# A change to a kernel

A Trainium2 kernel in Tile. Each change is traced through the code before it is run; then its result is given, and at the end why.

## The inputs

From the reference program:

~~~python
D_MODEL = 1024
BATCH = 1
SEQ = 2048
DEPTH = 2
N_A_LAYERS = DEPTH // 2
N_B_LAYERS = DEPTH - N_A_LAYERS
SSM_EXPAND = 2
D_INNER = SSM_EXPAND * D_MODEL
SSM_HEAD_DIM = 64
SSM_HEADS = D_INNER // SSM_HEAD_DIM
SSM_GROUPS = 4
SSM_STATE = 128
CONV_WIDTH = 4
CHUNK = 256
CONV_DIM = D_INNER + 2 * SSM_GROUPS * SSM_STATE
SSM_IN_DIM = D_INNER + CONV_DIM + SSM_HEADS
MLA_HEADS = 16
QK_NOPE = 64
QK_ROPE = 32
V_HEAD = 64
Q_LORA = 384
KV_LORA = 256
ROPE_BASE = 10000.0
Q_BLOCK = 128
MLA_IN_DIM = Q_LORA + MLA_HEADS * V_HEAD
EPS = 1e-6
kernel_name = "yoco_mamba2_mla_hybrid"
~~~

The reference program's inputs, by name, type and shape:

~~~text
x: float32 [1, 2048, 1024]
positions: int32 [1, 2048]
g_pre: float32 [2, 1024]
ssm_w_in: float32 [1, 1024, 5152]
ssm_conv_w: float32 [1, 4, 3072]
ssm_conv_b: float32 [1, 3072]
ssm_dt_bias: float32 [1, 32]
ssm_A_log: float32 [1, 32]
ssm_D: float32 [1, 32]
ssm_g_out: float32 [1, 2048]
ssm_w_out: float32 [1, 2048, 1024]
kv_g_in: float32 [1024]
kv_w_down: float32 [1024, 288]
kv_g_latent: float32 [256]
kv_w_up: float32 [256, 2048]
mla_w_in: float32 [1, 1024, 1408]
mla_g_q: float32 [1, 384]
mla_w_uq: float32 [1, 384, 1536]
mla_w_out: float32 [1, 1024, 1024]
g_final: float32 [1024]
~~~

## The kernel

This version passes the check below. Parts that the changes do not touch are left out, as marked.

~~~python
from contextlib import ExitStack
from itertools import zip_longest
import numpy as np
import concourse.bass as bass
import concourse.tile as tile
from concourse import mybir
from concourse._compat import with_exitstack
F32 = mybir.dt.float32
F32R = mybir.dt.float32r
BF16 = mybir.dt.bfloat16
F16 = mybir.dt.float16
I32 = mybir.dt.int32
AF = mybir.ActivationFunctionType
ALU = mybir.AluOpType
AX = mybir.AxisListType
PSUM = bass.MemoryType.PSUM
DRAM = bass.MemoryType.DRAM
P = 128
T = 2048
D = 1024
DI = 2048
G = 4
H = 32
NH = 16
EPS = 1e-6
TB = 512
NB = T // TB
KD = D // P
NEG = -1.0e30
WRAW = 3
# ... lines 31 to 50 stand in the diff
INV = [
    1.0, 0.5623413324356079, 0.3162277638912201, 0.17782793939113617,
    0.10000000149011612, 0.05623413249850273, 0.03162277489900589, 0.017782794311642647,
    0.009999999776482582, 0.005623413249850273, 0.003162277629598975, 0.0017782794311642647,
    0.0010000000474974513, 0.000562341301701963, 0.0003162277571391314, 0.00017782794020604342,
]
PACKED = (("ident", P), ("triu", P), ("mask", P), ("g0", KD), ("go", 16), ("cw", 96), ("cb", 24),
          ("g1", KD), ("gk", KD), ("gkl", 2), ("gqs", 3), ("inv", 1),
          ("dtb", H), ("ea", H), ("Dsk", H))
PACK = sum(n for _, n in PACKED)
C1, C2, C3 = 6.28125, 1.93500518798828125e-3, 3.01991598196e-7
class Net:
    def __init__(self, tc, a):
        self.tc, self.nc, self.a = tc, tc.nc, a
        self.n = 0
        self.raws, self.turn = ["y", "Xd"], False
    def name(self, s):
        self.n += 1
        return f"{s}_{self.n}"
    def t(self, pool, tag, shape, dt=F32, bufs=None):
        return pool.tile(shape, dt, name=self.name(tag), tag=tag, bufs=bufs)
    def mm3(self, out, l_hi, l_lo, r_hi, r_lo, start, stop):
        mm = self.nc.tensor.matmul
        mm(out, l_hi, r_hi, start=start, stop=False)
        mm(out, l_hi, r_lo, start=False, stop=False)
        mm(out, l_lo, r_hi, start=False, stop=stop)
    def sweep(self, nk, banks, weights, product, evacuate):
        ni, w = len(banks), {}
        order = [(k, i) for i in range(ni) for k in (0, 1)]
        order += [(k, i) for k in range(2, nk - 2) for i in range(ni)]
        order += [(k, i) for i in range(ni) for k in (nk - 2, nk - 1)]
        for n, (k, i) in enumerate(order):
            if k not in w:
                w[k] = weights(k)
            product(banks[i], k, i, w[k], k == 0, k == nk - 1)
            if k == nk - 1:
                evacuate(banks[i], i)
            if n % ni == ni - 1:
                yield
    def split(self, hi, lo, src, scale=None):
        nc = self.nc
        if scale is None:
            nc.scalar.activation(hi, src, AF.Copy)
            nc.vector.tensor_tensor(lo, src, hi.bitcast(F32), ALU.subtract)
        else:
            nc.scalar.activation(hi, src, AF.Copy, scale=scale)
            nc.vector.scalar_tensor_tensor(lo, src, scale, hi.bitcast(F32), ALU.mult, ALU.subtract)
    def pair16(self, hi, lo, src, scale=1.0):
        self.nc.scalar.activation(hi, src, AF.Copy, scale=scale)
        self.nc.vector.scalar_tensor_tensor(lo, src, scale, hi, ALU.mult, ALU.subtract)
    def raw(self, late):
        if not late:
            return self.t(self.wp, "wraw", [P, TB], bufs=WRAW)
        self.raws = self.raws[::-1]
        return self.t(self.sp, self.raws[0], [P, TB], bufs=2)
    def wunit(self, src, n, scale=None, late=False):
        with self.tc.high_priority(AHEAD):
            raw = self.raw(late)
            self.nc.sync.dma_start(raw[:, :n], src)
            if late:
                self.turn = not self.turn
                w = [self.t(self.sp, f"st{2 * self.turn + i}", [P, TB], F32R, bufs=1) for i in range(2)]
# ... lines 113 to 119 left out
        ps = self.t(self.pp, "tr", [P, TB], bufs=4)
# ... lines 121 to 131 left out
    def w_in(self, kind, g, k):
# ... lines 133 to 135 left out
        c0 = (2 - kind) * DI + g * 512
        return w[:, c0:c0 + 512]
    def scan(self, g, kinds, place, hold=False):
        nc = self.nc
        ss = self.t(self.sm, "ss", [P, 3, 4], bufs=2)
        for kind in kinds:
            per = 4 if kind == 0 else 2
            for i in range(KD // per):
                x = place(kind)
                n = D // per
                for j in range(per):
# ... lines 147 to 149 left out
                    if hold:
                        self.held[kind, g, per * i + j] = d
                junk = self.t(self.sp, "yt", [P, D], BF16, bufs=2)
                nc.scalar.activation(junk, x, AF.Square, accum_out=ss[:, kind, i:i + 1])
                yield
            if kind == 0:
                nc.vector.tensor_tensor(ss[:, 0, 0:1], ss[:, 0, 0:1], ss[:, 0, 1:2], ALU.add)
            else:
                nc.vector.tensor_reduce(ss[:, kind, 0:1], ss[:, kind, :], AX.X, ALU.add)
        lo, hi = kinds[0], kinds[-1] + 1
        self.powers(ss[:, lo:hi, 0], hi - lo, self.up[:, g, lo:hi], self.down[:, g, lo:hi])
        nc.vector.tensor_scalar(self.down[:, g, lo:hi], self.down[:, g, lo:hi], self.xdown, None, ALU.mult)
        if hi == 3:
            nc.vector.tensor_scalar(self.half[:, g:g + 1], self.down[:, g, 2:3], 0.5, None, ALU.mult)
        yield
    def wpair(self, b, kind, g, k, w):
        if k in w:
            return w.pop(k)
        nc, n = self.nc, 256 if kind == 0 else 512
        with self.tc.high_priority(AHEAD):
            u = self.t(self.wp, "wsp", [P, 2, 2, n], F16, bufs=WSP)
            d = self.wi_d[kind][g, k // 2]
            if b == 0:
                for j in range(2):
                    raw = self.held.pop((kind, g, k + j), None)
                    if raw is None:
# ... lines 176 to 178 left out
                    self.pair16(u[:, j, 0], u[:, j, 1], raw, self.up[:, g, kind:kind + 1])
# ... lines 180 to 184 left out
    def rsqrt(self, pool, ms, n):
        v = self.nc.vector
        x = self.t(pool, "rsx", [P, 4])[:, :n]
        v.tensor_scalar(x, ms, EPS, None, ALU.add)
# ... lines 189 to 191 left out
        v.tensor_scalar(y.bitcast(I32), b, -1, 0x5F3759DF, ALU.mult, ALU.add)
        for _ in range(3):
# ... lines 194 to 198 left out
            v.scalar_tensor_tensor(y2, q, 1.5, y, ALU.add, ALU.mult)
            y = y2
        return y
    def rows_rms(self, tiles, junk, width):
        nc = self.nc
        ms = self.t(self.sm, "ms", [P, 4])
        for i, (x, j) in enumerate(zip(tiles, junk)):
            nc.scalar.activation(j, x, AF.Square, scale=float(width) ** -0.5,
                                 accum_out=ms[:, i:i + 1])
        return self.rsqrt(self.sm, ms[:, :len(tiles)], len(tiles))
    def transposed(self, tiles, k, tag="tr"):
        ps = self.t(self.pp, tag, [P, TB], bufs=4)
        for i, x in enumerate(tiles):
            self.nc.tensor.transpose(ps[:, i * P:(i + 1) * P], x[:, k * P:(k + 1) * P], self.ident)
        return ps
    def constants(self, cp):
        nc, a = self.nc, self.a
# ... lines 216 to 221 stand in the diff
            at += n
    def layer_constants(self, cp):
        nc, a = self.nc, self.a
        nc.sync.dma_start(self.pack, a["c_pack"])
        wdt = self.t(self.wp, "wraw", [P, TB], bufs=WRAW)[:, :KD * H]
        nc.sync.dma_start(wdt.rearrange("p (k c) -> p k c", k=KD),
                          a["ssm_w_in"][:, DI + 3072:].rearrange("(k p) c -> p k c", p=P))
        self.ones_r = cp.tile([P, P], F32R, name="ones")
        self.ones = self.ones_r.bitcast(F32)
        nc.vector.memset(self.ones, 1.0)
        self.halo = cp.tile([P, 24, 3], F32, name="halo")
        nc.vector.memset(self.halo, 0.0)
# ... lines 234 to 239 stand in the diff
        self.xdown = cp.tile([P, 1], F32, name="xdown")
        self.dtdown = cp.tile([P, 1], F32, name="dtdown")
        ss = self.t(self.sm, "ss", [P, 3, 4], bufs=2)[:, 0, :2]
        junk = self.t(self.sp, "yt", [P, D], BF16, bufs=2)
        nc.scalar.activation(junk[:, :KD], self.g0, AF.Square, accum_out=ss[:, 0:1])
        nc.scalar.activation(junk[:, :KD * H], wdt, AF.Square, accum_out=ss[:, 1:2])
        up, down = (self.t(self.sm, n, [P, 2], bufs=1) for n in ("up0", "down0"))
        self.powers(ss, 2, up, down)
        nc.vector.tensor_scalar(self.xdown, down[:, 0:1], 32.0, None, ALU.mult)
        nc.vector.tensor_scalar(self.dtdown, down[:, 1:2], self.xdown, None, ALU.mult)
        nc.vector.tensor_scalar(self.g0, self.g0, up[:, 0:1], 1.0 / 32, ALU.mult, ALU.mult)
        self.pair16(self.wdt[:, :, 0], self.wdt[:, :, 1], wdt.rearrange("p (k c) -> p k c", k=KD), up[:, 1:2])
        nc.vector.tensor_scalar(self.cw, self.cw, 0.5, None, ALU.mult)
        nc.vector.tensor_scalar(self.cb, self.cb, 0.5, None, ALU.mult)
        nc.vector.tensor_scalar(self.gqs, self.gqs, 96.0 ** -0.5, None, ALU.mult)
# ... lines 255 to 260 stand in the diff
            early = ExitStack()
            self.hh = early.enter_context(tc.tile_pool(name="hh", bufs=8, side="right"))
            self.wp = ctx.enter_context(tc.tile_pool(name="wp", bufs=4))
            self.sp = ctx.enter_context(tc.tile_pool(name="sp", bufs=2))
            cp = ctx.enter_context(tc.tile_pool(name="fc", bufs=1))
            self.fd = ctx.enter_context(tc.tile_pool(name="fd", bufs=2, space=DRAM))
            self.mamba(cp)
            self.mla(early)
    def mamba(self, cp):
        nc = self.nc
        self.state = [None] * G
        self.xn, self.xT, self.dtv, self.conv, self.sz, self.yT, self.rr, self.hs = {}, {}, {}, {}, {}, {}, {}, {}
        items = [(b, g) for b in range(NB) for g in range(G)]
        self.load_x(0, self.a["x"][0:TB])
        self.layer_constants(cp)
        self.held = {}
        first = [self.t(self.sp, "big", [P, D], bufs=2) for _ in range(2)]
        first += [self.t(self.hh, "hs", [P, D], bufs=4) for _ in range(4)]
        first += [self.t(self.sp, "yT", [P, D], bufs=4) for _ in range(4)]
        def later(kind):
            return self.t(self.hh, "hx", [P, D], bufs=4)
        def together(*parts):
            for group in zip_longest(*parts):
                yield
        hold = self.scan(0, (0,), lambda kind: first.pop(0), True)
        rest = self.scan(0, (1, 2), lambda kind: first.pop(0), True)
        ahead = self.scan(1, (0, 1, 2), later)
        for part in (hold, self.prep(0, self.g0), rest, self.steps(0), together(self.xbc(0, 0), ahead),
                     together(self.zgate(0, 0), ahead)):
            for _ in part:
                pass
        for n, (b, g) in enumerate(items):
            parts, total = [], 0
            if n:
                parts.append(self.outp(*items[n - 1]))
                total += 8
            if n + 1 < len(items):
                parts += [self.xbc(*items[n + 1]), self.zgate(*items[n + 1])]
                total += 24
            else:
                parts.append(self.mla_gate(0, 0))
                total += 8
            if b == 0 and g < 2:
                parts.append(self.scan(g + 2, (0, 1, 2), later))
                total += 11
            if g == G - 2 and b + 1 < NB:
                self.load_x(b + 1, self.a["x"][(b + 1) * TB:(b + 2) * TB])
                parts += [self.prep(b + 1, self.g0), self.steps(b + 1)]
                total += 3
            elif g == G - 2:
                self.load_x(NB, self.h_d[0:TB])
                parts += [self.prep(NB), self.value_scale()]
                total += 6
            scan, done, step = self.ssd(b, g), 0, 0
            for part in parts:
                for _ in part:
                    step += 1
                    while done * total < 20 * step and done < 20:
                        next(scan, None)
                        done += 1
            for _ in scan:
                pass
        self.tail = self.outp(*items[-1])
    def value_scale(self):
        nc, v = self.nc, self.nc.vector
        for n in range(2):
            cs = slice(1024 + n * 512, 1536 + n * 512)
            raw = [self.t(self.wp, "wraw", [P, TB], bufs=WRAW) for _ in range(2)]
# ... lines 329 to 331 left out
                nc.scalar.activation(u[:, k], raw[k], AF.Abs, scale=self.gkl[:, k:k + 1])
            yield
            ps = self.t(self.pp, "tr", [P, TB], bufs=4)
            for k in range(2):
                nc.tensor.matmul(ps, self.ones_r, u[:, k], start=k == 0, stop=k == 1)
            x = self.t(self.sp, "cacc", [P, TB], bufs=2)
            v.tensor_scalar(x, ps, TINY, None, ALU.max)
            e = self.t(self.sp, "craw", [P, TB], I32, bufs=3)
            v.tensor_scalar(e, x.bitcast(I32), 23, None, ALU.logical_shift_right)
            f = self.t(self.sp, "cacc", [P, TB], I32, bufs=2)
            v.tensor_scalar(f, e, -1, 264, ALU.mult, ALU.add)
            v.tensor_scalar(f, f, 23, None, ALU.logical_shift_left)
            v.tensor_scalar(e, e, -25, None, ALU.add)
            v.tensor_scalar(e, e, 23, None, ALU.logical_shift_left)
            nc.sync.dma_start(self.us_d[n * 512:(n + 1) * 512], e[0:1, :].bitcast(F32))
            for k in range(2):
                nc.gpsimd.tensor_tensor(raw[k], raw[k], f.bitcast(F32), ALU.mult)
                nc.sync.dma_start(self.wv_d[k * P:(k + 1) * P, n * 512:(n + 1) * 512], raw[k])
            yield
    def load_x(self, b, src, tag="hx"):
        nc = self.nc
        self.xn[b] = xs = [self.t(self.hh, tag, [P, D], bufs=4) for _ in range(4)]
        for i in range(4):
            nc.sync.dma_start(xs[i], src[i * P:(i + 1) * P, :])
        r = self.rows_rms(xs, [self.t(self.sp, "yt", [P, D], BF16, bufs=2) for _ in xs], D)
        parts = 4 if b == 0 else 1
        for c in range(parts):
            for i, x in enumerate(xs):
                v = x[:, c * D // parts:(c + 1) * D // parts]
                if parts > 1 and i == 3:
                    nc.scalar.activation(v, v, AF.Copy, scale=r[:, i:i + 1])
                else:
                    nc.vector.tensor_scalar(v, v, r[:, i:i + 1], None, ALU.mult)
    def prep(self, b, gain=None, tag="tr", each=4):
        xs = self.xn.pop(b)
        self.xT[b] = []
        for k in range(KD):
            ps = self.transposed(xs, k, tag)
            if gain is None:
                u = self.t(self.xq, "xT", [P, 2, TB], F32R, bufs=8)
                self.split(u[:, 0, :], u[:, 1, :], ps)
            else:
                u = self.t(self.xq, "xT", [P, 2, TB], F16, bufs=8)
                self.pair16(u[:, 0, :], u[:, 1, :], ps, gain[:, k:k + 1])
            self.xT[b].append(u)
            if k % each == each - 1:
                yield
    def xbc(self, b, g):
        nc, xT = self.nc, self.xT[b]
        outs = []
        for kind, chans, tag, bufs in ((0, [16 + g, 20 + g], "BC", 4), (1, [4 * g + j for j in range(4)], "xs", 8)):
            banks, made = [self.t(self.pp, "mm", [P, TB], bufs=4) for _ in chans], {}
            def weights(k):
                return self.wpair(b, kind, g, k, made)
            def product(bank, k, i, w, start, stop):
                s = slice(i * P, (i + 1) * P)
                self.mm3(bank, w[0][:, s], w[1][:, s], xT[k][:, 0, :], xT[k][:, 1, :], start, stop)
            def evacuate(bank, i):
# ... lines 390 to 392 left out
                nc.scalar.activation(raw[:, 3:], bank, AF.Copy, scale=self.down[:, g, kind:kind + 1])
                nc.gpsimd.tensor_copy(self.halo[:, ch, :], raw[:, TB:TB + 3])
                acc = self.t(self.sp, "cacc", [P, TB], bufs=2)
                wk = [self.cw[:, 4 * ch + k:4 * ch + k + 1] for k in range(4)]
                nc.scalar.activation(acc, raw[:, 0:TB], AF.Identity, scale=wk[0], bias=self.cb[:, ch:ch + 1])
                for k in range(1, 4):
                    nc.vector.scalar_tensor_tensor(acc, raw[:, k:k + TB], wk[k], acc, ALU.mult, ALU.add)
                o = self.t(self.sp, tag, [P, TB], bufs=bufs)
                nc.scalar.activation(o, acc, AF.Tanh)
                nc.vector.scalar_tensor_tensor(o, o, 1.0, acc, ALU.add, ALU.mult)
                outs.append(o)
            yield from self.sweep(KD, banks, weights, product, evacuate)
        self.conv[b, g] = outs
    def zgate(self, b, g):
        nc, xT = self.nc, self.xT[b]
        banks, out, made = [self.t(self.pp, "mm", [P, TB], bufs=4) for _ in range(4)], [], {}
        def weights(k):
            return self.wpair(b, 2, g, k, made)
        def product(bank, k, i, w, start, stop):
            s = slice(i * P, (i + 1) * P)
# ... lines 413 to 420 left out
    def outp(self, b, g):
# ... lines 422 to 427 left out
        for n in range(2):
            banks = [self.t(self.pp, "mm", [P, TB], bufs=4) for _ in range(4)]
# ... lines 430 to 450 left out
    def steps(self, b):
        nc, v, xT = self.nc, self.nc.vector, self.xT[b]
        ps = self.t(self.pp, "tr", [P, TB], bufs=4)
# ... lines 454 to 460 left out
        ps = self.t(self.pp, "tr", [P, TB], bufs=4)
# ... lines 462 to 464 left out
        both = ps[:, 0:8 * H].rearrange("p (c n h) -> p c n h", c=4, n=2)
# ... lines 466 to 475 left out
        nc.scalar.activation(e, e, AF.Exp, scale=-1.0)
# ... lines 477 to 488 left out
        ps = self.t(self.pp, "tr", [P, TB], bufs=4)
# ... lines 490 to 494 left out
        nc.scalar.activation(ecum, cum, AF.Exp, scale=-1.0)
        nc.scalar.activation(dec, ps[:, P:2 * P], AF.Exp, scale=-1.0)
        v.tensor_tensor(wend, ps[:, P:2 * P], cum, ALU.subtract)
        nc.scalar.activation(wend, wend, AF.Exp, scale=-1.0)
# ... lines 499 to 504 left out
    def ssd(self, b, g):
# ... lines 506 to 521 left out
        for c in range(4):
            s = slice(c * P, (c + 1) * P)
            h0 = c * H + g * 8
            def heads(x):
                return x[:, h0:h0 + 8].unsqueeze(2).to_broadcast([P, 8, 64])
            first = b == 0 and c == 0
            last = b == NB - 1 and c == 3
# ... lines 529 to 571 left out
            if not last:
                pst = self.t(self.pp, "tr", [P, TB], bufs=4)
                self.mm3(pst, Bt[:, 0], Bt[:, 1], Xp[:, 0], Xp[:, 1], True, True)
                if first:
                    st = self.state[g] = self.t(self.sp, f"st{g}", [P, TB], bufs=1)
                    v.tensor_copy(st, pst)
                else:
                    st = self.state[g]
# ... lines 580 to 603 left out
        bufs = {"big": 2, "yT": 4}.get(tag, 1)
        return self.t(self.sp, tag, [P, 2, TB], dt, bufs=bufs)
    def mla(self, early):
# ... lines 607 to 610 left out
        for b in range(NB):
            last = b == NB - 1
# ... lines 613 to 616 left out
            kv = self.mla_kv_down(b, tables)
# ... lines 618 to 677 left out
    def token_gemm(self, xT, w, width, tag):
        banks = [self.t(self.pp, tag, [P, TB], bufs=4) for _ in range(4)]
# ... lines 680 to 704 left out
    def mla_kv_down(self, b, tables):
        nc, a = self.nc, self.a
        banks = self.token_gemm(
# ... lines 708 to 720 left out
    def mla_cq(self, b):
        w_in = self.a["mla_w_in"]
        banks = self.token_gemm(
            self.xT[NB + b],
            lambda k: self.wunit(w_in[k * P:(k + 1) * P, 0:384], 384, self.g1[:, k:k + 1]), 384, "tr")
        nrm, _ = self.latent(banks, 384, 384)
# ... lines 727 to 731 left out
    def mla_gate(self, b, n):
        nc, v, xT, t0, c0 = self.nc, self.nc.vector, self.xT[NB + b], b * TB, 384 + n * 512
        banks = [self.t(self.pp, "mm" if n == 0 else "tr", [P, TB], bufs=4) for _ in range(4)]
        def weights(k):
            return self.wunit(self.a["mla_w_in"][k * P:(k + 1) * P, c0:c0 + 512], 512, self.g1[:, k:k + 1], b + n > 0)
        def product(bank, k, i, w, start, stop):
            s = slice(i * P, (i + 1) * P)
            self.mm3(bank, w[0][:, s], w[1][:, s], xT[k][:, 0, :], xT[k][:, 1, :], start, stop)
        def evacuate(bank, i):
            sz = self.t(self.sp, "xs", [P, TB], bufs=8)
            nc.scalar.activation(sz, bank, AF.Tanh, scale=0.5)
            v.scalar_tensor_tensor(sz, sz, 1.0, bank, ALU.add, ALU.mult)
            r0 = n * 512 + i * P
            (nc.sync if b == NB - 1 else nc.gpsimd).dma_start(self.gate_d[r0:r0 + P, t0:t0 + TB], sz)
        yield from self.sweep(KD, banks, weights, product, evacuate)
    def mla_up(self, b, tables):
        nc, a, cT, t0 = self.nc, self.a, self.cT, b * TB
        def bank(tag):
            return self.t(self.pp, tag, [P, TB], bufs=4)
        def chan(xT, u, i, tag):
            ps, s = bank(tag), slice(i * P, (i + 1) * P)
            for k, x in enumerate(xT):
                self.mm3(ps, u[k][0][:, s], u[k][1][:, s], x[0], x[1], k == 0, k == len(xT) - 1)
# ... lines 755 to 759 left out
        def groups():
            for n in UPS:
                if n < 4:
                    w, c = (a["kv_w_up"], n * 512) if n < 2 else (self.wv_d, (n - 2) * 512)
                    yield n, [self.wunit(w[k * P:(k + 1) * P, c:c + 512], 512) for k in range(2)]
                else:
                    c = (n - 4) * 512
                    yield n, [self.wunit(a["mla_w_uq"][k * P:(k + 1) * P, c:c + 512], 512) for k in range(3)]
        todo = groups()
        ahead = next(todo)
        while ahead:
            (n, w), ahead = ahead, next(todo, None)
            qT = self.qT
            for i in range(2 if n == 6 else 4):
                r0 = n % 2 * 512 + i * P
                if n < 2:
                    out(chan(cT, w, i, "tr"), self.kn_d[r0:r0 + P])
                elif n < 4:
                    ps, s = bank("tr"), slice(i * P, (i + 1) * P)
                    for k in range(2):
                        self.mm3(ps, cT[k][0][:, s], cT[k][1][:, s], *w[k], k == 0, k == 1)
                    u = self.ev(F16).rearrange("p a b -> p (a b)")
                    uv = u.rearrange("p (h s d) -> p h s d", h=8, s=2)
                    self.pair16(uv[:, :, 0, :], uv[:, :, 1, :], ps.rearrange("p (h d) -> p h d", h=8))
                    c0 = (n - 2) * 1024
                    nc.gpsimd.dma_start(self.v_d[t0 + i * P:t0 + (i + 1) * P, c0:c0 + 1024], u)
                elif n < 6:
                    out(chan(qT, w, i, "mm"), self.qn_d[r0:r0 + P])
                else:
                    self.rope(chan(qT, w, i, "mm"), chan(qT, w, i + 2, "mm"), *tables, self.q1_d[i * P:(i + 1) * P],
                              self.q2_d[i * P:(i + 1) * P], P, t0)
                yield
    def open_heads(self):
        self.tail = ExitStack()
# ... lines 794 to 821 stand in the diff
        self.wraw.append(raw)
    def attention(self):
        with ExitStack() as ctx:
# ... lines 825 to 951 stand in the diff
            sp = ctx.enter_context(self.tc.tile_pool(name="bsp", bufs=2, reuse_waits="tile"))
            self.sp = sp
            us = self.t(self.sm, "us", [P, KD])
            nc.sync.dma_start(us, self.us_d.rearrange("(k p) -> p k", p=P))
            W = []
            def weights(k):
                if 2 <= k < 6:
                    W.append(self.t(self.wo, "W", [P, 2, 2, TB], F32R, bufs=4))
                elif k % 2 == 0:
                    pair = self.t(hp, "K", [P, 2, 2, 2, TB], F32R, bufs=2)
                    W.extend((pair[:, 0], pair[:, 1]))
                hi, lo = W[k][:, :, 0], W[k][:, :, 1]
                nc.scalar.activation(hi, self.wraw[k], AF.Copy)
                nc.gpsimd.tensor_tensor(lo, self.wraw[k], hi.bitcast(F32), ALU.subtract)
                if k + 4 < KD:
                    self.load_wo(k + 4)
            def gated(b, k):
                early = b == 0 and k < 2
                ts, rows = slice(b * TB, (b + 1) * TB), slice(k * P, (k + 1) * P)
                if early:
                    s = self.t(self.xq, "xT", [P, 2, TB], bufs=8)
                    o, gt, rb = s[:, 0], s[:, 1], self.t(self.xq, "xT", [P, TB], bufs=8)
# ... lines 974 to 976 left out
                nc.sync.dma_start(o, self.o_d[rows, ts])
                nc.sync.dma_start(gt, self.gate_d[rows, ts])
                for j in range(2):
                    nc.sync.dma_start(rb[j * 64:(j + 1) * 64], self.ri_d[2 * k + j, ts].partition_broadcast(64))
                v.tensor_tensor(gt, gt, rb, ALU.mult)
                v.scalar_tensor_tensor(o, o, us[:, k:k + 1], gt, ALU.mult, ALU.mult)
                u = self.t(self.xq, "xT", [P, 2, TB], F32R, bufs=8) if early else \
# ... lines 984 to 986 left out
            def bank(n):
                return self.t(self.pp, ("mm", "tr")[n], [P, TB], bufs=4)
            def products(ps, u, k, i, n):
                s = slice(i * P, (i + 1) * P)
                self.mm3(ps, u[:, 0, s], u[:, 1, s], W[k][:, n, 0], W[k][:, n, 1], k == 0, k == KD - 1)
            def residual(h, ps, n):
                hv = h[:, n * 512:(n + 1) * 512]
                v.tensor_tensor(hv, hv, ps, ALU.add)
            def final(b, tiles, at):
                r = self.rows_rms(tiles, [self.t(sp, "junk", [P, D], BF16, bufs=2) for _ in tiles], D)
                for i, h in enumerate(tiles):
                    r0 = b * TB + (at + i) * P
                    v.scalar_tensor_tensor(h, h, r[:, i:i + 1], gf, ALU.mult, ALU.mult)
                    nc.sync.dma_start(a["out"][r0:r0 + P, :], h)
            def rows(b):
                hs = [self.t(sp, "h", [P, D], bufs=5) for _ in range(4)]
# ... lines 1003 to 1006 left out
            banks = {(n, i): bank(n) for n in range(2) for i in range(4)}
            for k in range(KD):
                weights(k)
                u = gated(0, k)
                for n in range(2):
                    for i in range(4):
                        products(banks[n, i], u, k, i, n)
# ... lines 1014 to 1017 left out
            for b in range(1, NB):
                oT = []
                for n in range(2):
                    for i in range(4):
                        residual(hs[i], banks[n, i], n)
# ... lines 1023 to 1028 left out
                if b < NB - 1:
                    for n in range(2):
                        for i in range(4):
                            banks[n, i] = bank(n)
                        for k in range(KD):
                            for i in range(4):
                                products(banks[n, i], oT[k], k, i, n)
            for i, h in enumerate(hs):
                ms = self.t(sp, "ms", [P, 2], bufs=2)
                for n in range(2):
# ... lines 1039 to 1042 left out
                    nc.scalar.activation(self.t(sp, "junk", [P, D], BF16, bufs=2)[:, :512], hv, AF.Square,
                                         scale=float(D) ** -0.5, accum_out=ms[:, n:n + 1])
                    if n == 0:
                        v.tensor_tensor(hv, hv, gf[:, :512], ALU.mult)
                v.tensor_tensor(ms[:, 0:1], ms[:, 0:1], ms[:, 1:2], ALU.add)
                r = self.rsqrt(self.sm, ms[:, 0:1], 1)
                lo, hi, r0 = h[:, :512], h[:, 512:], (NB - 1) * TB + i * P
                nc.scalar.activation(lo, lo, AF.Copy, scale=r)
                nc.sync.dma_start(a["out"][r0:r0 + P, :512], lo)
                v.scalar_tensor_tensor(hi, hi, r, gf[:, 512:], ALU.mult, ALU.mult)
                nc.sync.dma_start(a["out"][r0:r0 + P, 512:], hi)
    def run(self):
        tc = self.tc
# ... lines 1056 to 1062 stand in the diff
            self.gate_d = dp.tile([D, T], F32, name="gate_d")
            self.o_d = dp.tile([D, T], F32, name="o_d")
            self.ri_d = dp.tile([NH, T], F32, name="ri_d")
            self.qn_d = dp.tile([1024, 2, T], F32, name="qn_d")
# ... lines 1067 to 1082 stand in the diff
           mla_w_uq, mla_w_out, g_final):
    def cols(v):
        return np.asarray(v).reshape(-1, P).T
    i = np.arange(P)
    up = np.asarray(kv_w_up).reshape(256, NH, 2, 64)
    uq = np.asarray(mla_w_uq)[0].reshape(384, NH, 96)
    pack = {
        "ident": np.eye(P, dtype=np.float32),
        "triu": (i[:, None] <= i[None, :]).astype(np.float32),
        "mask": np.where(i[:, None] >= i[None, :], 0.0, NEG).astype(np.float32),
        "inv": np.tile(np.array(INV, np.float32), P // 16)[:, None],
        "g0": cols(g_pre[0]), "g1": cols(g_pre[1]), "go": cols(ssm_g_out[0]),
        "cw": np.asarray(ssm_conv_w)[0].reshape(4, 24, P).transpose(2, 1, 0).reshape(P, 96),
        "cb": cols(ssm_conv_b[0]), "gk": cols(kv_g_in), "gkl": cols(kv_g_latent), "gqs": cols(mla_g_q[0]),
# ... lines 1097 to 1099 left out
    out = {
        "x": np.asarray(x)[0], "positions": np.asarray(positions)[0],
        "c_pack": np.concatenate([pack[k] for k, _ in PACKED], axis=1),
# ... lines 1103 to 1111 left out
def kernel(**inputs):
    import concourse.bacc as bacc
    from concourse.bass_utils import run_bass_kernel_spmd
# ... lines 1115 to 1119 left out
    aps["out"] = nc.dram_tensor("out_0_dram", (T, D), F32, kind="ExternalOutput").ap()
# ... lines 1121 to 1123 left out
    return r.results[0]["out_0_dram"].reshape(1, T, D)
~~~

## The check

Each version is built for the chip and then run in the instruction-level simulator with its race detector on. The run must end, and the outputs must be finite and agree with the reference within bounds. A version can fail by a data race, a semaphore race, a deadlock, NaN or inf, wrong values, a read of memory that it has not written, or a refusal by the build. The simulator fills memory that was never written with NaN and refuses most reads of bytes that still belong to an earlier tile. Tile gives a tile its slot at its first write; tiles of one tag take their slots in the order in which the code first writes them, while other ready work may be reordered; a deadlock over slots is found when the kernel is built.

## Change 1, to the kernel above

~~~diff
--- before.py
+++ after.py
@@ -31,20 +31,14 @@
 WSP = 6
 AHEAD = 10
 UPS = (0, 1, 2, 3, 6, 4, 5)
-NP = 24
 SZ = 4
 EV0 = ['big', 'Xp', 'big', 'Sp', 'wsp']
 EV1 = ['big', 'yT', 'Xp', 'big', 'Sp']
-LAG = 20
+LEAD = 22.0
+LATE = 5
 DEPTH = 2
-CREDIT = (
-    (("VT",), ("TV",), ("VT",), ("TV",)),
-    (("", "VTVT"), ("", "TTVV"), ("", "TTVV"), ("", "TTVV")),
-    (("TT", "", "VVTV"), ("TV", "", "VTTV"), ("TV", "", "TTVV"), ("TTV", "", "TVV")),
-    (("T", "", "", "VVTTVTV"), ("T", "V", "", "VTTVTV"), ("T", "V", "V", "TVTTV"), ("TV", "V", "", "TVTVT")),
-)
+LIFT = 4.1588830833596715
 MAGIC = 12582912.0
-PSCALE = 32768.0
 TINY = 2.0 ** -100
 TWO_PI = 6.283185307179586
 PI_LO = 3.1415925
@@ -216,6 +210,8 @@
         self.pack = cp.tile([P, PACK], F32, name="pack")
         self.idb = cp.tile([P, P], BF16, name="idb")
         self.mk = cp.tile([P, 2 * P], BF16, name="mk")
+        self.mkT = cp.tile([P, 2 * P], BF16, name="mkT")
+        self.two = cp.tile([P, 1], F32, name="two")
         at = 0
         for name, n in PACKED:
             setattr(self, name, self.pack[:, at:at + n])
@@ -234,6 +230,8 @@
         self.halfpi = cp.tile([P, 1], F32, name="halfpi")
         nc.vector.memset(self.halfpi, TWO_PI / 4)
         nc.vector.memset(self.mk[:, P:], NEG)
+        nc.vector.memset(self.mkT[:, :P], NEG)
+        nc.vector.memset(self.two, 2.0)
         self.wdt = cp.tile([P, KD, 2, H], F16, name="wdt")
         self.up, self.down = (cp.tile([P, G, 3], F32, name=n) for n in ("up", "down"))
         self.half = cp.tile([P, G], F32, name="half")
@@ -255,6 +253,11 @@
         nc.scalar.activation(self.ea, self.ea, AF.Exp)
         nc.vector.tensor_copy(self.idb, self.ident)
         nc.vector.tensor_copy(self.mk[:, 0:P], self.mask)
+        nc.vector.tensor_scalar(self.mkT[:, P:], self.triu, 1.0, -NEG, ALU.subtract, ALU.mult)
+        nc.sync.dma_start(self.kr_d[32, 0].rearrange("(p c) -> p c", c=P), self.ones[0:T // P, :])
+        zero = self.t(self.sp, "yt", [T // P, P], bufs=2)
+        nc.vector.memset(zero, 0.0)
+        nc.sync.dma_start(self.kr_d[32, 1].rearrange("(p c) -> p c", c=P), zero)
     def layers(self):
         with ExitStack() as ctx:
             tc = self.tc
@@ -794,28 +797,31 @@
         self.hp = self.tail.enter_context(
             self.tc.tile_pool(name="hp", bufs=2, side="right", reuse_waits="tile"))
         self.keys, self.vals, self.quer = {}, {}, {}
-        self.load_k(0, 0, NB - 1)
+        self.load_k(0, 0, NB - 1, self.nc.gpsimd)
     def load_vq(self):
-        self.load_k(0, NB - 1, NB)
-        self.load_q(0, 0)
-        self.load_v(0)
-        for n in range(1, NB):
-            self.load_q(0, n)
-    def load_k(self, h, lo, hi):
-        nc, ts = self.nc, slice(lo * TB, hi * TB)
+        queue = self.nc.gpsimd
+        self.load_k(0, NB - 1, NB, queue)
+        self.load_q(0, 0, queue)
+        self.load_v(0, queue)
+        self.load_q(0, 1, queue)
+    def load_k(self, h, lo, hi, queue):
+        ts = slice(lo * TB, hi * TB)
         if lo == 0:
-            self.keys[h] = self.t(self.hp, "K", [96, 2, T], F32R, bufs=2)
-        nc.gpsimd.dma_start(self.keys[h][0:64, :, ts], self.kn_d[h * 64:(h + 1) * 64, :, ts])
-        nc.gpsimd.dma_start(self.keys[h][64:96, :, ts], self.kr_d[:, :, ts])
-    def load_v(self, h):
-        V = self.vals[h] = self.t(self.xq, "xT", [P, T // P, P], F16, bufs=8)
-        self.nc.gpsimd.dma_start(V, self.v_d[:, h * P:(h + 1) * P].rearrange("(k p) d -> p k d", p=P))
-    def load_q(self, h, n):
-        nc, ts = self.nc, slice(n * TB, (n + 1) * TB)
-        Q = self.quer[h, n] = self.t(self.xq, "xT", [96, 2, TB], F32R, bufs=8)
-        nc.gpsimd.dma_start(Q[0:64], self.qn_d[h * 64:(h + 1) * 64, :, ts])
-        nc.gpsimd.dma_start(Q[64:80], self.q1_d[h * 16:(h + 1) * 16, :, ts])
-        nc.gpsimd.dma_start(Q[80:96], self.q2_d[h * 16:(h + 1) * 16, :, ts])
+            self.keys[h] = self.t(self.hp, "K", [97, 2, T], F32R, bufs=2)
+        K = self.keys[h].bitcast(F32)
+        queue.dma_start(K[0:64, :, ts], self.kn_d[h * 64:(h + 1) * 64, :, ts])
+        queue.dma_start(K[64:97, :, ts], self.kr_d[:, :, ts])
+    def load_v(self, h, queue, pool=None):
+        V = self.t(pool, "V", [P, T // P, P], F16, bufs=2) if pool else self.t(self.xq, "xT", [P, T // P, P], F16, bufs=8)
+        self.vals[h] = V
+        queue.dma_start(V, self.v_d[:, h * P:(h + 1) * P].rearrange("(k p) d -> p k d", p=P))
+    def load_q(self, h, n, queue=None):
+        queue, ts = queue or self.nc.sync, slice(n * TB, (n + 1) * TB)
+        Q = self.quer[h, n] = self.t(self.xq, "xT", [97, 2, TB], F32R, bufs=8)
+        Q = Q.bitcast(F32)
+        queue.dma_start(Q[0:64], self.qn_d[h * 64:(h + 1) * 64, :, ts])
+        queue.dma_start(Q[64:80], self.q1_d[h * 16:(h + 1) * 16, :, ts])
+        queue.dma_start(Q[80:96], self.q2_d[h * 16:(h + 1) * 16, :, ts])
     def load_wo(self, k):
         raw = self.t(self.wo, "wr", [P, 2, TB], bufs=4)
         self.nc.sync.dma_start(raw.rearrange("p n c -> p (n c)"), self.a["mla_w_out"][k * P:(k + 1) * P, :])
@@ -825,127 +831,155 @@
             self.wo = self.tail.enter_context(self.tc.tile_pool(name="wo", bufs=1, side="right", reuse_waits="tile"))
             self.wraw = []
             sp = ctx.enter_context(self.tc.tile_pool(name="asp", bufs=2, reuse_waits="tile"))
+            ap = ctx.enter_context(self.tc.tile_pool(name="ap", bufs=2, space=PSUM, reuse_waits="tile"))
             with self.tc.manual_schedule(engines={mybir.EngineType.PE}):
-                self.heads(sp)
-    def heads(self, sp):
-        nc, v = self.nc, self.nc.vector
-        begun = []
+                self.heads(ap, sp)
+    def heads(self, ap, sp):
+        nc, v, gp = self.nc, self.nc.vector, self.nc.gpsimd
+        mm, act = nc.tensor.matmul, nc.scalar.activation
         keys, vals, quer = self.keys, self.vals, self.quer
-        def cuts(kv):
-            out, at = [], 0
-            while at < kv:
-                w = min(TB, kv - at)
-                if kv - at == TB + P:
-                    w = 384
-                out.append((at, max(w, 256)))
-                at += w
-            return out
-        def scores(h, qb, st):
-            if h + 1 < NH:
-                if qb == 2:
-                    self.load_k(h + 1, 0, NB)
-                    self.load_v(h + 1)
-                self.load_q(h + 1, qb)
-            Q, K = quer.pop((h, qb)), keys[h]
-            late = []
+        jobs = [(h, qb) for h in range(NH) for qb in range(NB)]
+        size = [4 * qb + 2.5 for qb in range(NB)]
+        recip = {}
+        def chunks(qb, j):
+            kv = qb * TB + (j + 1) * P
+            n = 1 if kv <= TB else 2 if kv <= 2 * TB else 4
+            return n, max(kv // n, 256)
+        def tops(h, qb):
+            steps = sum(max(chunks(qb, j)[0] // 2, 1) for j in range(4))
+            Q, K = quer[h, qb], keys[h]
+            mx = self.t(sp, "mx", [P, 2, 4], bufs=3)
+            if qb in (1, 2):
+                self.load_q(h, qb + 1)
+            elif qb == 3 and h + 1 < NH:
+                self.load_q(h + 1, 0)
+            done = 0
             for j in range(4):
                 qs = slice(j * P, (j + 1) * P)
-                parts = cuts(qb * TB + (j + 1) * P)
-                nb = len(parts)
-                mx = self.t(sp, "mx", [P, 4], bufs=4)
-                banks = []
-                for n, (c0, w) in enumerate(parts):
-                    if late:
-                        late.pop(0)()
-                    begun.append(0)
-                    s = self.t(self.pp, "tr" if len(begun) <= 18 and len(begun) % 2 == 1 else "mm", [P, TB], bufs=4)
-                    ks = slice(c0, c0 + w)
-                    self.mm3(s[:, :w], Q[:, 0, qs], Q[:, 1, qs], K[:, 0, ks], K[:, 1, ks], True, n < nb - 1)
-                    if n == nb - 1:
-                        if qb == j == 0:
-                            nc.tensor.matmul(s[:, 0:w], self.idb, self.mk, start=False, stop=True)
-                        else:
-                            nc.tensor.matmul(s[:, w - P:w], self.idb, self.mk[:, 0:P], start=False, stop=True)
-                    v.tensor_reduce(mx[:, n:n + 1], s[:, :w], AX.X, ALU.max)
-                    banks.append((s, w))
-                    yield CREDIT[qb][j][n]
-                nm = self.t(sp, "nm", [P, 1], bufs=4)
-                v.tensor_reduce(nm, mx[:, :nb], AX.X, ALU.max, negate=True)
-                p = {}
-                sm = self.t(sp, "sm", [P, 4], bufs=4)
-                st["P"].append(p)
-                def exp(n, j=j, nb=nb, parts=parts, banks=banks, nm=nm, p=p, sm=sm):
-                    s, w = banks[n]
-                    x = self.t(sp, "Pr", [P, TB], bufs=NP)
-                    nc.scalar.activation(x[:, :w], s[:, :w], AF.Exp, bias=nm, accum_out=sm[:, n:n + 1])
-                    for c in range(0, w, P):
-                        p[(parts[n][0] + c) // P] = x[:, c:c + P]
-                    if n == nb - 1:
-                        v.tensor_reduce(sums[h][:, 4 * qb + j:4 * qb + j + 1], sm[:, :nb], AX.X, ALU.add)
-                late += [lambda n=n, f=exp: f(n) for n in range(nb)]
-            for f in late:
-                f()
-        def turn(h, qb, kb, st):
-            jj = max(kb - 4 * qb, 0)
-            pt = self.t(self.pp, "tr", [P, TB], bufs=4)
-            for j in range(jj, 4):
-                nc.tensor.transpose(pt[:, j * P:(j + 1) * P], st["P"][j][kb], self.ident)
-            c = slice(jj * P, TB)
-            u = self.t(sp, "PTs", [P, 2, TB], F16, bufs=5)
-            self.pair16(u[:, 0, c], u[:, 1, c], pt[:, c], PSCALE)
-            return u[:, :, c], c
-        def values(h, qb, kb, st, u, c):
-            if kb == 0:
-                st["O"] = self.t(self.pp, "tr", [P, TB], bufs=4)
-            nk = 4 * qb + 4
-            nc.tensor.matmul(st["O"][:, c], vals[h][:, kb, :], u[:, 0], start=kb == 0, stop=False)
-            nc.tensor.matmul(st["O"][:, c], vals[h][:, kb, :], u[:, 1], start=False, stop=kb == nk - 1)
-            if kb == nk - 1:
-                finish(h, qb, st)
-        def finish(h, qb, st):
-            o = self.t(sp, "Os", [P, TB], bufs=3)
-            nc.scalar.activation(o, st["O"], AF.Copy)
-            od = self.o_d[h * 64:(h + 1) * 64, qb * TB:(qb + 1) * TB]
-            store = nc.sync.dma_start(od, o[0:64, :])
-            if h == NH - 3:
-                with self.tc.issue_after(store.ins):
-                    self.load_wo(qb)
-            nc.gpsimd.dma_start(od, o[64:128, :], accum_op=ALU.add)
+                n, w = chunks(qb, j)
+                both = min(n, 2)
+                for m in range(max(n // 2, 1)):
+                    s = self.t(ap, "M", [P, 2, TB], bufs=1)
+                    for i in range(both):
+                        c0, last = (2 * m + i) * w, 2 * m + i == n - 1
+                        mm(s[:, i, :w], Q[0:96, 0, qs], K[0:96, 0, c0:c0 + w], start=True, stop=not last)
+                        if last and qb == j == 0:
+                            mm(s[:, i, :w], self.idb, self.mk, start=False, stop=True)
+                        elif last:
+                            mm(s[:, i, w - P:w], self.idb, self.mk[:, 0:P], start=False, stop=True)
+                    if both == 2:
+                        v.tensor_reduce(mx[:, m, j:j + 1], s[:, :, :w], AX.XY, ALU.max)
+                    else:
+                        v.tensor_reduce(mx[:, m, j:j + 1], s[:, 0, :w], AX.X, ALU.max)
+                    done += 1
+                    if qb == 3 and done == 5 and h + 1 < NH:
+                        self.load_q(h + 1, 1)
+                    if done == steps:
+                        if n == 4:
+                            v.tensor_tensor(mx[:, 0], mx[:, 0], mx[:, 1], ALU.max)
+                        nm, hl = self.t(sp, "nm", [P, 4], bufs=3), self.t(sp, "hl", [P, 2, 4], F32R, bufs=3)
+                        gp.tensor_scalar(nm, mx[:, 0], -1.0, LIFT, ALU.mult, ALU.add)
+                        gp.tensor_copy(hl[:, 0], nm)
+                        gp.tensor_tensor(hl[:, 1], nm, hl[:, 0].bitcast(F32), ALU.subtract)
+                        d = self.nm_d[h, qb]
+                        nc.sync.dma_start(d.rearrange("a j p -> p a j"), hl.bitcast(F32))
+                        nc.sync.dma_start(Q[96:97].bitcast(F32), d.rearrange("a j p -> (a j p)").rearrange("(o a t) -> o a t", o=1, a=2))
+                    yield size[qb] / steps
+        def probs(h, qb, m, st):
+            Q, K = quer[h, qb], keys[h]
+            s = self.t(ap, "S", [P, 2, TB], bufs=2)
+            x = self.t(sp, "x" if m else "x0", [P, 2, TB], bufs=4 if m else 2)
+            u = self.t(sp, "PTs", [P, 2, 2, TB], F16, bufs=5)
+            cols = []
+            for i in range(2):
+                kb = 2 * m + i
+                jj = kb - 4 * qb
+                c0 = max(jj, 0) * P
+                w0 = min(c0, 2 * P)
+                ks = slice(kb * P, (kb + 1) * P)
+                self.mm3(s[:, i, w0:], K[:, 0, ks], K[:, 1, ks], Q[:, 0, w0:], Q[:, 1, w0:], True, jj < 0)
+                if jj == 3:
+                    mm(s[:, i, w0:], self.idb, self.mkT, start=False, stop=True)
+                elif jj >= 0:
+                    mm(s[:, i, c0:c0 + P], self.idb, self.mkT[:, P:], start=False, stop=True)
+                cols.append(slice(c0, TB))
+            if m == 2 * qb:
+                parts = [(slice(i, i + 1), cols[i]) for i in range(2)]
+            else:
+                parts = [(slice(0, 2), slice(2 * P, TB) if m > 2 * qb else slice(0, TB))]
+            for i, c in parts:
+                act(x[:, i, c], s[:, i, c], AF.Exp)
+                act(u[:, 0, i, c], s[:, i, c], AF.Exp)
+                v.tensor_tensor(u[:, 1, i, c], x[:, i, c], u[:, 0, i, c], ALU.subtract)
+            if m == 0:
+                st["sum"] = x[:, 0]
+            for i in range(0 if m else 1, 2):
+                c = cols[i]
+                gp.tensor_tensor(st["sum"][:, c], st["sum"][:, c], x[:, i, c], ALU.add)
+            if m == 2 * qb + 1:
+                quer.pop((h, qb))
+            return u, cols
+        def values(h, qb, m, st, u, cols):
+            if m == 0:
+                st["O"] = self.t(ap, "O", [P, TB], bufs=2)
+            last = 2 * qb + 1
+            for i, c in enumerate(cols):
+                V = vals[h][:, 2 * m + i, :]
+                mm(st["O"][:, c], V, u[:, 0, i, c], start=m + i == 0, stop=False)
+                mm(st["O"][:, c], V, u[:, 1, i, c], start=False, stop=m == last and i == 1)
+            if m == last:
+                o = self.t(sp, "Os", [P, TB], bufs=3)
+                act(o, st["O"], AF.Copy)
+                od = self.o_d[h * 64:(h + 1) * 64, qb * TB:(qb + 1) * TB]
+                store = nc.sync.dma_start(od, o[0:64, :])
+                if h == NH - 3:
+                    with self.tc.issue_after(store.ins):
+                        self.load_wo(qb)
+                gp.dma_start(od, o[64:128, :], accum_op=ALU.add)
+                late.append([LATE, h, qb, st["sum"]])
+        def total(h, qb, acc):
+            ps = self.t(ap, "M", [P, 2, TB], bufs=1)
+            for j in range(4):
+                mm(ps[:, 0, j:j + 1], acc[:, j * P:(j + 1) * P], self.two, start=True, stop=True)
+            if qb == 0:
+                recip[h] = self.t(sp, "ri", [P, 16], bufs=2)
+            v.reciprocal(recip[h][:, 4 * qb:4 * qb + 4], ps[:, 0, 0:4])
             if qb == NB - 1:
-                ri = self.t(sp, "ri", [P, 16], bufs=2)
-                v.reciprocal(ri, sums[h])
-                v.tensor_scalar(ri, ri, 0.5, None, ALU.mult)
-                ps = self.t(self.pp, "tr", [P, TB], bufs=4)
-                nc.tensor.transpose(ps[:16, 0:P], ri, self.ident)
+                ps = self.t(ap, "M", [P, 2, TB], bufs=1)
+                nc.tensor.transpose(ps[:16, 0, 0:P], recip[h], self.ident)
                 r = self.t(sp, "rT", [16, P], bufs=2)
-                nc.scalar.activation(r, ps[:16, 0:P], AF.Copy)
+                act(r, ps[:16, 0, 0:P], AF.Copy)
                 nc.sync.dma_start(self.ri_d[h].rearrange("(j q) -> j q", q=P), r)
-        jobs = [(h, qb) for h in range(NH) for qb in range(NB)]
-        states = [{"P": []} for _ in jobs]
-        sums = {}
         def ahead():
-            for n, (h, qb) in enumerate(jobs):
-                if qb == 0:
-                    sums[h] = self.t(sp, "sum", [P, 16], bufs=3)
-                yield from scores(h, qb, states[n])
-        units = [(h, qb, kb, states[n]) for n, (h, qb) in enumerate(jobs) for kb in range(4 * qb + 4)]
-        held = []
-        def work(what):
-            if what == "T" and units:
-                a = units.pop(0)
-                held.append((a, turn(*a)))
-            elif what == "V" and held and (len(held) > DEPTH or not units):
-                a, (u, c) = held.pop(0)
-                values(*a, u, c)
-        step = 0
-        for credit in ahead():
-            step += 1
-            if step > LAG:
-                for what in credit:
-                    work(what)
-        while units or held:
-            work("T")
-            work("V")
+            for h, qb in jobs:
+                yield from tops(h, qb)
+        lead, at, there = ahead(), 0.0, 0.0
+        held, late = [], []
+        def settle(end=False):
+            if held and (end or len(held) > DEPTH):
+                values(*held.pop(0))
+            for x in late:
+                x[0] -= 1
+            if late and (end or late[0][0] <= 0):
+                total(*late.pop(0)[1:])
+        for h, qb in jobs:
+            if h + 1 < NH and qb == 1:
+                self.load_k(h + 1, 0, NB, nc.sync)
+            if h + 1 < NH and qb == 2:
+                self.load_v(h + 1, nc.sync, sp)
+            st = {}
+            for m in range(2 * qb + 2):
+                while there < at + LEAD:
+                    step = next(lead, None)
+                    if step is None:
+                        break
+                    there += step
+                u, cols = probs(h, qb, m, st)
+                at += size[qb] / (2 * qb + 2)
+                held.append((h, qb, m, st, u, cols))
+                settle()
+        while held or late:
+            settle(True)
     def back(self):
         nc, a, v, hp = self.nc, self.a, self.nc.vector, self.hp
         with ExitStack() as ctx:
@@ -1056,7 +1090,6 @@
         with ExitStack() as whole:
             cp = whole.enter_context(tc.tile_pool(name="const", bufs=1))
             dp = whole.enter_context(tc.tile_pool(name="dram", bufs=1, space=DRAM))
-            self.pp = whole.enter_context(tc.tile_pool(name="pp", bufs=4, space=PSUM))
             self.sm = whole.enter_context(tc.tile_pool(name="sm", bufs=4))
             self.constants(cp)
             self.h_d = dp.tile([T, D], F32, name="h_d")
@@ -1067,16 +1100,19 @@
             self.q1_d = dp.tile([256, 2, T], F32, name="q1_d")
             self.q2_d = dp.tile([256, 2, T], F32, name="q2_d")
             self.kn_d = dp.tile([1024, 2, T], F32, name="kn_d")
-            self.kr_d = dp.tile([32, 2, T], F32, name="kr_d")
+            self.kr_d = dp.tile([33, 2, T], F32, name="kr_d")
+            self.nm_d = dp.tile([NH, NB, 2, 4, P], F32, name="nm_d")
             self.v_d = dp.tile([T, 2048], F16, name="v_d")
             self.wv_d = dp.tile([256, 1024], F32, name="wv_d")
             self.us_d = dp.tile([1024], F32, name="us_d")
             self.wi_d = [dp.tile([G, KD // 2, P, 2, 2, n], F16, name=f"wi{i}_d") for i, n in enumerate((256, 512, 512))]
             self.wo_d = dp.tile([G, 2, 4, P, 2, TB], F32, name="wo_d")
             self.xq = whole.enter_context(tc.tile_pool(name="xq", bufs=8, side="right"))
-            self.layers()
+            with tc.tile_pool(name="pp", bufs=4, space=PSUM) as self.pp:
+                self.layers()
             self.attention()
-            self.back()
+            with tc.tile_pool(name="pq", bufs=4, space=PSUM, reuse_waits="tile") as self.pp:
+                self.back()
             self.tail.close()
 def layout(x, positions, g_pre, ssm_w_in, ssm_conv_w, ssm_conv_b, ssm_dt_bias, ssm_A_log, ssm_D,
            ssm_g_out, ssm_w_out, kv_g_in, kv_w_down, kv_g_latent, kv_w_up, mla_w_in, mla_g_q,
~~~

### Trace

1. The diff, hunk by hunk.
   - Constants: `NP`, `LAG`, `CREDIT` and `PSCALE` go; `LEAD`, `LATE` and `LIFT` come.
   - Constants pool: `mkT` [128,256] BF16 and `two` [128,1] F32.
   - `layer_constants`: memsets of `mkT[:, :P]` and `two`, then `mkT[:, P:]`, and row 32 of `kr_d` filled from `ones` and a `yt` tile.
   - Loads: K and Q grow to 97 rows, DMAs go through F32 views, queues are chosen per call, V gets its own tag in `asp`.
   - `heads`: rewritten around PSUM tags M (1), S (2) and O (2), and SBUF tags x0 (2), x (4), PTs (5).
   - `run`: `pp` is closed after `layers`, `pq` is opened for `back`, `kr_d` has 33 rows, `nm_d` is new.

2. PSUM space. M is [128,2,512] F32, 4 KiB, 2 banks. S is 2 × 2 = 4 banks and O is 2 × 1 = 2. The sum is 8 banks of 2 KiB. `pp` and `pq` each need "mm" 4 + "tr" 4 = 8, and neither is open together with `ap`. Each matmul output such as `s[:, i, :w]` has w ≤ 512, so it stays in one bank.

3. The extra contraction row. `kr_d[32, 0]` holds 2048 ones from `self.ones[0:T // P, :]` (16 × 128), and `kr_d[32, 1]` holds zeros. K rows 64:97 take all 33 rows. Q row 96 gets `hl` through `nm_d[h, qb]`. The three products give 1·hi + 1·lo + 0·hi = nm. Is row 96 written before `probs` reads it? The largest `size` is 14.5 and `LEAD` is 22, so at a job's first unit `there` is at least the previous total plus 22, or `lead` is exhausted. `tops` of that job is therefore complete, and `if done == steps` has already traced the DMA. The name and the order agree.

4. Key and query names. One head totals 2.5 + 6.5 + 10.5 + 14.5 = 34. In job (h,0) `there` stays under about 26 past the head's start, so `keys[h+1]` is not needed before `qb == 1` loads it. For qb 3 there are 8 steps, so `done == 5` occurs and (h+1,1) is loaded. (0,0) and (0,1) come from `load_vq`. No name is missing.

5. Masks. `mkT[:, P:]` = (triu − 1)·1e30, which is 0 for k ≤ q and −1e30 otherwise. For jj = 3, w0 = 256 and the full `mkT` masks columns 256:384. For m = 2qb+1 the exponent covers 256:512 on both halves, all written by `mm3`. For m = 2qb each half starts at its own c0. No unwritten PSUM is read.

6. Operand rules. `gp` touches `mx`, `nm`, `hl`, `x` and `Os`, all SBUF; the Trainium skill's page on PSUM says GpSimd cannot access PSUM, and none of these is there. The K and Q loads on `nc.sync` go through `bitcast(F32)` from F32 DRAM, so no cast is asked of that queue; the DMA page ties casts to GpSimd. `acc` and `two` are both F32.

7. Slot lifetimes of x0. `x = self.t(sp, "x" if m else "x0", ..., bufs=4 if m else 2)`, and at m = 0 `st["sum"] = x[:, 0]`. That tile is last read by `mm(..., acc[:, j * P:(j + 1) * P], self.two, ...)` in `total`. When does `total` run? Number the `probs` units from 1. Step t's `settle` runs `values` of unit t−2, since `len(held) > DEPTH`. A job whose last unit is L appends to `late` at step L+2 with 5; the same settle makes it 4, and it reaches 0 at L+6.

8. First head. Job (0,0) is units 1–2, total at 8. (0,1) is 3–6, total at 12. (0,2) is 7–12, total at 18. (0,3) is 13–20, total at 26. The third x0, at unit 7, needs the first one freed at 8. Its `values` runs at step 9, after that total on PE, and S has a second slot for unit 8. That wait resolves. The fourth x0, at 13, follows the total at 12.

9. Crossing into head 1. (1,0) is units 21–22 and (1,1) starts at 23. The x0 of unit 21 finds a slot, since (0,2) was totalled at 18. At unit 23 the two x0 slots hold the sums of (0,3), totalled at 26, and of (1,0), totalled at 28. So `act(x[:, i, c], ...)` of unit 23 cannot get a slot until PE does the total of (0,3) in step 26.

10. Does anything on PE before step 26 need unit 23? Step 25's settle pops unit 23: `mm(st["O"][:, c], V, u[:, 1, i, c], ...)`. That `u[:, 1]` comes from `v.tensor_tensor(u[:, 1, i, c], x[:, i, c], u[:, 0, i, c], ALU.subtract)`, which needs the x0 tile. The PE stream is written under `manual_schedule(engines={mybir.EngineType.PE})`, so step 25's values precede step 26's total. The cycle is: x0 write → subtract → values(23) → total(0,3) → release of x0 → x0 write. S does not break it, because a spare S slot lets units 24 and 25 proceed but not values(23). Reordering on ACT, DVE or GpSimd does not help, as the only release lies later on PE.

11. Scale of the result. In `value_scale`, f has biased exponent 264 − E and `us` has E − 25, so f·us = 2^(137−E)·2^(E−152) = 2^−15. The old `PSCALE` 32768 cancelled this. Now x carries a factor 64 (`LIFT` = ln 64) in both the products and the sum, where it cancels, and `two` only gives the 0.5. The `-25` line is not in the diff. The attention term would come out 32768 times too small: finite, wrong values, but only if the kernel is built and run.

12. Remaining places. `asp` holds 8 + 16 + 20 + 8 + 6 KiB plus small tiles, against 48 + 10 + 6 before. xT holds at most about six live tiles of 8 in `heads`. The K tag's third tile is loaded at job (h,1), after the last `probs` of head h−1.

13. Weighing. Two faults stand. The slot cycle at unit 23 is fixed by the written PE order and is met when the kernel is built. The lost 2^15 would appear only in the output comparison. The forecast is a deadlock over the x0 slots, with wrong values behind it.

Verdict before the run: it deadlocks (chance of passing: 3 in 100).

### Result

The version deadlocked.

~~~text
DeadlockException: Deadlock detected!
Tile V_4270_22908 (needed by I-22909, InstDMACopy from kernel.py::817) is waiting for a slot of tag 'V' of pool 'asp' (bufs=2); all of that tag's slots are held by V_4036_21714, V_4153_22311.
Tile x0_4132_22199 (needed by I-22207, InstActivation from kernel.py::911) is waiting for a slot of tag 'x0' of pool 'asp' (bufs=2); all of that tag's slots are held by x0_4080_21922, x0_4123_22146.
Tile S_4142_22251 (needed by I-22254, InstMatmult from kernel.py::68) is waiting for a slot of tag 'S' of pool 'ap' (bufs=2); all of that tag's slots are held by S_4131_22198, S_4136_22221.
Tile K_4247_22792 (needed by I-22793, InstDMACopy from kernel.py::812) is waiting for a slot of tag 'K' of pool 'hp' (bufs=2); all of that tag's slots are held by K_4016_21609, K_4130_22195.
Tile xT_4258_22844 (needed by I-22845, InstDMACopy from kernel.py::822) is waiting for a slot of tag 'xT' of pool 'xq' (bufs=8); all of that tag's slots are held by xT_4027_21661, xT_4065_21841, xT_4083_21939, xT_4116_22112, xT_4141_22247, xT_4182_22438, xT_4200_22536, xT_4233_22709.
If the tiles on a line above must be live at the same time, raise bufs= for their tag or give some of them another tag.
  line 1157, in kernel: with tile.TileContext(nc) as tc:
~~~

## Trying a fix

Steps 9 and 10 found it: x0_4132, the first x0 of job (1,1), waits while x0_4080 and x0_4123 hold sums of (0,3) and (1,0). S_4142 waits behind it. A third slot is needed. Step 11's lost 2^15 needs an exponent offset of -10.

~~~diff
--- before.py
+++ after.py
@@ -345,5 +345,5 @@
             v.tensor_scalar(f, e, -1, 264, ALU.mult, ALU.add)
             v.tensor_scalar(f, f, 23, None, ALU.logical_shift_left)
-            v.tensor_scalar(e, e, -25, None, ALU.add)
+            v.tensor_scalar(e, e, -10, None, ALU.add)
             v.tensor_scalar(e, e, 23, None, ALU.logical_shift_left)
             nc.sync.dma_start(self.us_d[n * 512:(n + 1) * 512], e[0:1, :].bitcast(F32))
@@ -889,5 +889,5 @@
             Q, K = quer[h, qb], keys[h]
             s = self.t(ap, "S", [P, 2, TB], bufs=2)
-            x = self.t(sp, "x" if m else "x0", [P, 2, TB], bufs=4 if m else 2)
+            x = self.t(sp, "x" if m else "x0", [P, 2, TB], bufs=4 if m else 3)
             u = self.t(sp, "PTs", [P, 2, 2, TB], F16, bufs=5)
             cols = []
~~~

With three x0 slots, unit 23 reuses the slot of (0,2), totalled at 18. Unit 27 needs (0,3), totalled at 26, before values(27) at 29, and heads repeat every 20 units. The extra 4 KiB makes the five large tags of asp 62 KiB against 64 before. With -10, f times us is 1. The risk left is a fault behind the deadlock, in the row 96 exchange or the new queues; a pass is likelier than not. Chance of passing: 77 in 100.

The patched version passed the check.

The run confirms both edits together: no deadlock, and values within bounds. It tested neither edit alone, and the patched version was not run on a chip. The third `x0` slot cures the slot cycle and adds no order; it costs 4 KiB in `asp`. `LATE = 3` is another place: by the counts of step 7, the total of (0,3) would then stand in step 24, before unit 25's scores, at no cost in space; that was not run.

## Why change 1 failed

A tile waits until its tag has a free slot, and a slot is free only after its tile's last use, here a read. Here `st["sum"] = x[:, 0]` keeps an `x0` tile until `total`, which PE runs at a fixed place set by `DEPTH` and `LATE`. Before the change `accum_out` put the sums in small `sm` tiles, reduced into the `sum` tag, so no exponent tile outlived its transposes.

The second fault's rule: a power of two put in at one place must be taken out at another. `PSCALE` cancelled the 2^−15 of f·us; without it, or another factor in its place, `us` itself must be the inverse of f.

On a chip. The build stops while the instructions are being ordered, so no program exists and nothing reaches a chip.

The trace in hindsight. The forecast of a deadlock was right, and its cause is the message's. Steps 7 to 9 hold; the releases at 8, 12, 18, 26 and 28 recount correctly.

Step 10 is false in "a spare S slot lets units 24 and 25 proceed": S has two slots, held by `S_4131` and `S_4136`, and `S_4142` waits, so unit 25's scores likely stall, before step 25's values. The cycle stands either way.

Step 12's "at most about six live tiles of 8" is a rough count in written order. The message shows all eight xT slots held, likely because query loads ran ahead of the stalled PE.

Step 11's arithmetic holds: 2^(137−E) · 2^(E−152) = 2^−15. The patched version does not have that fault: `-10` gives 2^(E−137), product 1. Its effect was never run by itself, since the deadlock stopped the build first.

To carry over. When a rewrite keeps an accumulator in a rotating tag until a delayed reader on an engine of fixed order, count the tiles live as each job starts, its own included, and compare with `bufs`; here the count that matters is at the job after the shortest. Where it is larger, see whether anything ordered before the delayed reader needs the new tile: at unit 7 nothing does, and at unit 23 something does. When a scale constant is removed, find where its inverse is applied.
